# A change to a kernel

A Trainium2 kernel in raw Bass. Each change is traced through the code before it is run; then its result is given, and at the end why.

## The inputs

From the reference program:

~~~python
D_MODEL = 2048
BATCH = 1
SEQ = 256
DEPTH = 1
HEAD_DIM = 64
N_HEADS_SWA = 16
N_KV_SWA = 2
N_HEADS_FOX = 16
WINDOW = 128
BLOCK = 128
D_FF = 5632
CONV_WIDTH = 3
EPS = 1e-6
D_SWA = N_HEADS_SWA * HEAD_DIM
D_KV_SWA = N_KV_SWA * HEAD_DIM
D_FOX = N_HEADS_FOX * HEAD_DIM
D_MIX = D_SWA + D_FOX
D_IN = D_SWA + 2 * D_KV_SWA + 3 * D_FOX + N_HEADS_FOX
CTX_LEN = 256
GRID_W = 64
N_Q_HEADS = D_MODEL // (2 * HEAD_DIM)
N_KV_HEADS = N_Q_HEADS // 4
ATTN_WIDTH = N_Q_HEADS * HEAD_DIM
KV_WIDTH = N_KV_HEADS * HEAD_DIM
POOL_WINDOWS = (2, 4, 8, 16)
POOL_GROUPS = len(POOL_WINDOWS)
POOL_WIDTH = D_MODEL - ATTN_WIDTH
POOL_GROUP_DIM = POOL_WIDTH // POOL_GROUPS
MIX_WIDTH = ATTN_WIDTH + POOL_WIDTH
IN_WIDTH = ATTN_WIDTH + 2 * KV_WIDTH + POOL_WIDTH
D_FF_2 = 4 * D_MODEL
ROPE_BASE = 10000.0
N_MOD = 6
NEG_INF = -1e30
_drawn_inputs = setup_inputs
def setup_inputs(seed=0):
    out = dict(first_inputs(seed))
    for name, value in second_inputs(seed + 1).items():
        if name != "x":
            out[name + "_2"] = value
    return out
def setup_inputs(seed=0):
    import zlib
    import numpy as np
    out = dict(_drawn_inputs(seed))
    spreads = {}
    factors = {'conv_b': 3.515,
     'ctx_2': 6.005,
     'norm_attn_w_2': 8.0,
     'norm_mlp_w_2': 8.0,
     'b_ada_2': 2.928,
     'attn_sink_2': 8.0,
     'pool_scale_2': 4.858,
     'final_norm_w_2': 2.91}
    for name, (base, spread) in spreads.items():
        noise = np.random.default_rng([zlib.crc32(name.encode()), seed]).standard_normal(out[name].shape)
        drawn = base * np.exp(spread * noise) if base else spread * noise
        out[name] = __import__('jax').numpy.asarray(drawn.astype(out[name].dtype))
    for name, factor in factors.items():
        out[name] = (out[name] * factor).astype(out[name].dtype)
    return out
~~~

## The kernel

This version passes the check below. Parts that the changes do not touch are left out, as marked.

~~~python
from contextlib import ExitStack
import numpy as np
import concourse.bass as bass
from concourse import mybir
F32 = mybir.dt.float32
F32R = mybir.dt.float32r
ALU = mybir.AluOpType
ACT = mybir.ActivationFunctionType
AX_X = mybir.AxisListType.X
P = 128
TOK = 256
NB = TOK // P
D = 2048
# ... lines 14 to 16 left out
EPS = 1e-6
N = 512
CK = N // P
LOADK = 4
STEPK = 2
# ... lines 22 to 29 left out
W_IN2 = 2560
# ... lines 31 to 33 left out
GROUPS2 = 4
# ... lines 35 to 45 left out
PV = DH + 1
# ... lines 47 to 49 left out
FIRST_LOAD, FIRST_EVAC = {}, {}
_l = _e = 0
for _name, _n, _per in PHASES:
    FIRST_LOAD[_name], FIRST_EVAC[_name] = _l, _e
    _l += _n * _per
# ... lines 55 to 60 stand in the diff
    p = np.arange(P)[:, None]
    c = np.arange(TOK)[None, :]
# ... lines 63 to 84 left out
        lo, hi = np.clip(q - w // 2, 0, TOK), np.clip(q - w // 2 + w, 0, TOK)
        pool[:, g, :] = ((s >= lo) & (s < hi)) / (hi - lo).astype(np.float32) - (s == q)
    return t, np.ascontiguousarray(pool.reshape(NB, P, len(WINDOWS) * TOK).transpose(1, 0, 2))
def build(nc, a):
    ctx = ExitStack()
    base = (nc.sbuf_base + 63) // 64 * 64
    top = [base]
    at = {}
    def region(name, size):
        at[name] = top[0]
        top[0] += size
    KB_ = 1024
# ... lines 97 to 107 left out
    def place(name, shape, where, off=0, dt=F32):
        return nc.alloc_sbuf_tensor_at(name, shape, dt, offset=at[where] + off)
# ... lines 110 to 117 left out
    raw = place("raw", [P, 8, STEPK, N], "raw")
    w_hi = place("w_hi", [P, 4, STEPK, N], "whi", dt=F32R)
    w_lo = place("w_lo", [P, 4, STEPK, N], "wlo", dt=F32R)
    h_hi = place("h_hi", [P, KT, TOK], "h", dt=F32R)
    h_lo = place("h_lo", [P, KT, TOK], "h", 16 * KB_, F32R)
# ... lines 123 to 132 left out
    u_buf = place("u_buf", [P, NB, N], "tmp")
    conv = place("conv", [P, CK, TOK], "tmp", 4 * KB_)
# ... lines 135 to 157 left out
    pt2 = place("pt2", [P, 4, N], "tmp")
    tab2 = place("tab2", [P, C_END - C_MASK], "tmp", 8 * KB_)
# ... lines 160 to 165 stand in the diff
    junk = place("junk", [P, N], "tmp", 8 * KB_)
    stage = place("stage", [P, 7, P], "y", 4 * KB_)
    consts = small("consts", [P, P + 8])
    ident, qscale = consts[:, 0:P], consts[:, P:P + 8]
# ... lines 170 to 175 left out
    adac = small("adac", [P, 8, KT])
    silu = small("silu", [P, 2, KT])
    comb = small("comb", [P, KT])
# ... lines 179 to 181 left out
    ssq = small("ssq", [P, 8])
    xx = small("xx", [P, NB])
    dots = small("dots", [P, 2, NB, 4])
    sums = small("sums", [P, 4])
    unused = small("unused", [P, 1])
    rstd = small("rstd", [P, 4])
    rstdx = small("rstdx", [P, NB])
    rstdc = small("rstdc", [P, NB])
    sq = small("sq", [P, NB, 4])
# ... lines 191 to 203 left out
    G = ctx.enter_context(nc.psum_tensor("G", [P, 4, N], F32))
# ... lines 205 to 211 left out
    hi_ready, lo_ready, step_done = sem("hi_ready"), sem("lo_ready"), sem("step_done")
    bank_evac = sem("bank_evac")
    turned, up_read = sem("turned"), sem("up_read")
# ... lines 215 to 221 left out
    squared, mean_ready, root_ready, rstd_ready = sem("squared"), sem("mean_ready"), sem("root_ready"), sem("rstd_ready")
    xn_act, xn_dve, prep_turned, tmp_act, tmp_dve, prep_hi, h_ready = (
        sem("xn_act"), sem("xn_dve"), sem("prep_turned"), sem("tmp_act"), sem("tmp_dve"), sem("prep_hi"), sem("h_ready"))
    x_new, crossed, block_done = sem("x_new"), sem("crossed"), sem("block_done")
    vchain = sem("vchain")
    row_full, x_again, ctx_in, tab1_in, tab2_in, pool_in, final_in = (
        sem("row_full"), sem("x_again"), sem("ctx_in"), sem("tab1_in"), sem("tab2_in"), sem("pool_in"), sem("final_in"))
# ... lines 229 to 238 left out
    g_turned, g_copied, g_stored = sem("g_turned"), sem("g_copied"), sem("g_stored")
# ... lines 240 to 248 left out
    w_ada = tiles(a["w_ada_2"][0])
    def tokens(t):
# ... lines 251 to 267 stand in the diff
        return src.rearrange("p (g d) -> p g d", d=DH).unsqueeze(2).broadcast_to([P, n, 2, DH])
# ... lines 269 to 275 left out
    NARROW = 7
# ... lines 277 to 436 left out
    def _(act):
# ... lines 438 to 440 left out
        def square(src, total, out=junk):
            if taken[0]:
                act.wait_ge(squared, taken[0])
            act.activation(out[:], src, ACT.Square, accum_out=total).then_inc(squared, 1)
            taken[0] += 1
# ... lines 446 to 454 stand in the diff
            def scale(q):
                cols = slice(q * UCOLS, q * UCOLS + UCOLS)
                act.activation(dst[:, 0, cols], src[:, 0, cols], ACT.Copy, scale=r(q)).then_inc(xn_act, 1)
            return scale
        def high(name, q, gain, hi, k0=0):
# ... lines 460 to 468 left out
        def high_shifted(name, q, gain, shift, hi):
            act.wait_ge(prep_turned, PREP[name] + q + 1)
            if q >= 2:
                act.wait_ge(h_ready, PREP[name] + q - 1)
            for j in range(2):
                k = 2 * q + j
                ins = act.activation(split_tmp(q)[:, TOK * j:TOK * j + TOK], bank(q)[:, TOK * j:TOK * j + TOK], ACT.Identity,
                                     scale=gain[:, k:k + 1], bias=shift[:, k:k + 1])
# ... lines 477 to 487 stand in the diff
                if s + k < STEPS:
                    hi(s + k, d)
        def body(s, d=0, post=None, n=8):
            his(s + 3, 3, d)
            if post:
                post[0]()
            his(s + 6, 1, d)
            if post:
                post[1]()
            his(s + 7, n - 4, d)
        def evac(dst, parity, func=ACT.Copy, width=N, s=None, d=0, scaled=False):
# ... lines 499 to 505 left out
        s0 = 2 * FIRST_LOAD["in1"]
# ... lines 507 to 534 left out
        s0 = 2 * FIRST_LOAD["in1"]
# ... lines 536 to 608 left out
        s0 = 2 * FIRST_LOAD["out1"]
        scale = scale_rows(o1, o1, lambda q: rstd[:, q // 4 * NB:q // 4 * NB + 1])
# ... lines 611 to 647 left out
        def begin(s, high, scale=lambda q: None):
# ... lines 649 to 687 left out
        def y_squares(c):
            act.wait_ge(bank_evac, FIRST_EVAC["down1c"] + 2 * c + 2)
            squares(c, lambda b: y[:, b, c * N:c * N + N])
            act.wait_ge(crossed, c + 1)
            squares(c, lambda b: y[:, b, c * N:c * N + N], sums=dots[:, 0])
        def ctx_squares(g):
            squares(g, lambda b: cx[:, b, g * N:g * N + N], sums=sqc)
        ctx_scale = scale_rows(cx, cx, lambda q: rstdc[:, 0:1])
        def down_body(s, c):
# ... lines 697 to 729 stand in the diff
            if g == "a":
# ... lines 731 to 748 left out
            for c in range(1, 4):
                if n == 6:
# ... lines 751 to 772 stand in the diff
            dst = q2t[:, 4 * g:4 * g + 2, :] if g < 2 else k2t[:, 2 * (g - 2), :].rearrange("p (a n) -> p a n", a=2)
            act.activation(dst, tt((7 + g) % 2)[:, 0:2, :], ACT.Copy).then_inc(qk_act, 1)
# ... lines 775 to 825 left out
        s0 = 2 * FIRST_LOAD["out2"]
        for q in range(4):
            high("out2", q, None, h_hi)
        for q in range(4, UNITS):
            hi(s0 + q - 1)
            high("out2", q, gains[:, POOL_S:], h_hi, 8)
# ... lines 832 to 847 stand in the diff
                act.wait_ge(turned, u + 1 + du)
                act.wait_ge(a_ready, u + du)
                act.activation(conv[:], tt(0), ACT.Square).then_inc(up_read, 1)
            return square, lambda: None
        def group2(s, u, d, du, begun=False, last=False):
            for c in range(4):
                if c == 0 and begun:
                    his(s + 8, 3)
                else:
                    body(s + 8 * c, d, post2(u + c - 1, du) if c else None)
                up_evac(c, s + 8 * c + 8, d, ACT.Relu)
            for c in range(4):
                body(s + 32 + 8 * c, d, None if c else post2(u + 3, du))
                if last and c:
                    new_squares("final")(c - 1)
        group2(s0, u0, 0, 0, begun=True)
        with act.Fori(0, GROUPS2 - 2) as g:
# ... lines 865 to 875 stand in the diff
    @block.vector
    def _(dve):
        chain = [0]
        def link(ins):
            chain[0] += 1
            ins.then_inc(vchain, 1)
            dve.wait_ge(vchain, chain[0])
        def lo(s, d=0, width=N):
# ... lines 884 to 891 stand in the diff
        def ada_op(run, k, d=0, dt=0):
# ... lines 893 to 913 left out
        def ada_finish(q):
            dve.wait_ge(ada_summed, q + 2)
            part, bufs = ADA_ORDER[q]
            dve.tensor_tensor(adac[:, part, :], T[:, 3, 0:KT], bada[:, KT * part:KT * part + KT], ALU.add)
            if len(bufs) == 2:
# ... lines 919 to 934 stand in the diff
                cols = slice(q * UCOLS, q * UCOLS + UCOLS)
                for b in blocks:
                    ins = dve.tensor_scalar(dst[:, b, cols], src[:, b, cols], r(q, b), None, ALU.mult)
                ins.then_inc(xn_dve, 1)
            return scale
        def low(name, q, gain, hi, lo_out, k0=0):
            dve.wait_ge(prep_hi, PREP[name] + q + 1)
            if gain is None:
                ins = dve.tensor_tensor(pair_of(lo_out, q), bank(q), pair_of(hi, q).bitcast(F32), ALU.subtract)
            else:
                for j in range(2):
                    k = 2 * q + j
                    ins = dve.scalar_tensor_tensor(out=lo_out[:, k, :], in0=bank(q)[:, TOK * j:TOK * j + TOK],
# ... lines 948 to 953 stand in the diff
        dve.memset(ones_col[:], 1.0)
        dve.wait_ge(pre_turned, 1)
        dve.tensor_copy(premix[:], G[:, 3, 0:KT]).then_inc(pre_ready, 1)
        dve.wait_ge(pre_ready, 1)
        s0 = 2 * FIRST_LOAD["in1"]
# ... lines 959 to 1104 left out
        scale = scale_rows(o1, o1, lambda q, b: rstd[:, q // 4 * NB + b:q // 4 * NB + b + 1])
# ... lines 1106 to 1110 left out
        s0 = 2 * FIRST_LOAD["out1"]
# ... lines 1112 to 1124 left out
        def weighed(c, b):
            dve.tensor_tensor(y[:, b, c * N:c * N + N], G[:, 2 * (c % 2) + b, :], row[:, c * N:c * N + N],
                              ALU.mult).then_inc(bank_evac, 1)
# ... lines 1128 to 1145 left out
        def residual(q, z=None):
            cols = slice(q * UCOLS, q * UCOLS + UCOLS)
            for b in range(NB):
                src = y[:, b, cols] if z is None else z(b)
                ins = dve.scalar_tensor_tensor(out=x[:, b, cols], in0=src, scalar=rstd[:, b:b + 1], in1=x[:, b, cols],
                                               op0=ALU.mult, op1=ALU.add)
            ins.then_inc(x_new, 1)
# ... lines 1153 to 1176 left out
        def body(s, d=0, post=None, n=8, adas=(), k0=0):
            adas = list(adas)
            for k in range(k0, n):
                lo(s + 3 + k, d)
                if post and k == 2:
                    post[0]()
                elif post and k == 3:
                    post[1]()
                elif not post or k >= 4:
                    left = n - k if not post else n - max(k, 4)
                    for _ in range(-(-len(adas) // left)):
                        ada_op(*adas.pop(0))
# ... lines 1189 to 1211 left out
        def down_evac(c, e, d=0):
            dve.wait_ge(step_done, e + d)
            for b in range(NB):
                dve.tensor_tensor(y[:, b, c * N:c * N + N], y[:, b, c * N:c * N + N], G[:, 2 * (c % 2) + b, :],
                                  ALU.add).then_inc(bank_evac, 1)
# ... lines 1217 to 1231 stand in the diff
            if c == 1:
                los(s + 3, 3)
# ... lines 1234 to 1238 left out
            elif c == 2:
                los(s + 3, 3)
# ... lines 1241 to 1256 stand in the diff
            link(dve.tensor_tensor(dst[:], dst[:], gains[:, norm:norm + KT], ALU.mult))
        tile = 0
        for g, n, run_up, run_down, fin_up, fin_down in (("a", 8, 4, 5, None, 1), ("b", 8, 7, 8, 2, 3),
# ... lines 1260 to 1280 left out
            for c in range(4):
# ... lines 1282 to 1286 left out
                if n == 8 or c < 3:
# ... lines 1288 to 1322 stand in the diff
            cols = slice(DH * first, DH * (first + heads))
# ... lines 1324 to 1326 left out
            for s in range(2):
                ins = dve.tensor_tensor(rot5[:, :, :, s, :], qk5[:, :, :, 1 - s, :],
# ... lines 1329 to 1337 left out
        s0 = 2 * FIRST_LOAD["in2"]
# ... lines 1339 to 1381 left out
        s0 = 2 * FIRST_LOAD["out2"]
# ... lines 1383 to 1387 left out
        for c in range(4):
            if c == 0:
# ... lines 1390 to 1396 stand in the diff
                for b in range(NB):
# ... lines 1398 to 1416 stand in the diff
                dve.tensor_copy(a_hi[:, 4 * c:4 * c + 4, :], conv[:]).then_inc(a_first, 1)
                dve.wait_ge(a_first, u + 1 + du)
                dve.tensor_tensor(a_lo[:, 4 * c:4 * c + 4, :], conv[:], a_hi[:, 4 * c:4 * c + 4, :].bitcast(F32),
                                  ALU.subtract).then_inc(a_ready, 1)
            return lambda: None, split
        def group2(s, u, d, du, first=0, dk=0, dt=0, begun=False, last=False):
# ... lines 1423 to 1427 left out
            for c in range(4):
# ... lines 1429 to 1434 left out
                elif c < 3:
                    down_evac(c, s + 32 + 8 * c + 8, d)
                    dve.wait_ge(bank_evac, FIRST_EVAC["mlp2"] + 16 * GROUPS2 - 8 + 2 * c + 2)
                    gated(c)
# ... lines 1439 to 1454 stand in the diff
            ins = dve.tensor_tensor(x[:, :, cols], x[:, :, cols], y[:, :, cols], ALU.add)
            if c < 3:
                ins.then_inc(x_new, 1)
# ... lines 1458 to 1460 left out
        def weighed_out(cols, blocks):
            n = blocks.stop - blocks.start
            if cols.start == 0:
                dve.wait_ge(final_in, 16)
            dve.tensor_tensor(y[:, blocks, cols], x[:, blocks, cols],
                              final_row[:, cols].unsqueeze(1).broadcast_to([P, n, N]), ALU.mult)
        def g_row(half):
            dve.wait_ge(row_full, 64)
            dve.wait_ge(row_summed, half + 1)
            for c in (2 * half, 2 * half + 1):
                ins = dve.tensor_tensor(row[:, c * N:c * N + N], row[:, c * N:c * N + N], T[:, 2 + c % 2, :], ALU.add)
            ins.then_inc(row_added, 1)
            dve.wait_ge(row_added, half + 1)
        s0, u0 = 2 * FIRST_LOAD["mlp2"], UP0["mlp2"]
        dve.wait_ge(y_zero, 2)
        group2(s0, u0, 0, 0, begun=True)
# ... lines 1477 to 1484 stand in the diff
    @block.tensor
    def _(pe):
        def step(s, parity, acts, kt, first, last, ready=None, d=0, width=N):
            pe.wait_ge(hi_ready, s + 1 + d)
# ... lines 1489 to 1496 stand in the diff
                        ah, al = hi[:, kt + j, b * P:b * P + P], lo[:, kt + j, b * P:b * P + P]
# ... lines 1498 to 1502 left out
        def steps(s, k0, k1, parity, acts, ready, e=None, d=0, de=0, per=8, width=N):
            if k0 == 0 and e is not None and not (isinstance(e, int) and e <= 0):
                pe.wait_ge(bank_evac, e + de)
            for k in range(k0, k1):
                step(s + k, parity, acts, STEPK * k, k == 0, k == per - 1, ready(k), d, width)
        def prepped(name):
            return lambda k: (h_ready, PREP[name] + k + 1)
        H, A = [(h_hi, h_lo)], [(a_hi, a_lo)]
# ... lines 1511 to 1529 left out
        def begin(name, src, s, parity, ready):
            turns(name, src, 0, 3)
            steps(s, 0, 1, parity, H, ready)
            turns(name, src, 3, 5)
            steps(s, 1, 2, parity, H, ready)
            turns(name, src, 5, 7)
            steps(s, 2, 3, parity, H, ready)
            turns(name, src, 7, 8)
        def last_steps(s, acts, kt, ready):
# ... lines 1539 to 1542 left out
            for b in range(NB):
                for k in range(2):
                    for j in range(STEPK):
# ... lines 1546 to 1551 left out
                        mm = pe.matmul(G[:, 2 + b, :], al, wh, start=False, stop=last)
                    if b == 1:
# ... lines 1554 to 1559 stand in the diff
                               ones_col[:], start=True, stop=True)
            if q == 0 or c == len(accs(q)) - 1:
                mm.then_inc(ada_summed, 1)
# ... lines 1563 to 1584 left out
        s0, r = 2 * FIRST_LOAD["in1"], prepped("in1")
# ... lines 1586 to 1705 left out
        s0, e0, r = 2 * FIRST_LOAD["out1"], FIRST_EVAC["out1"], prepped("out1")
# ... lines 1707 to 1724 left out
        for g, n, fin_up, fin_down in (("a", 8, None, 1), ("b", 8, 2, 3), ("c", 6, None, 4)):
# ... lines 1726 to 1728 left out
            def ready(k, u0=u0):
                return a_ready, u0 + k + 1
# ... lines 1731 to 1746 left out
            with pe.Fori(0, n // 2 - 2) as i:
# ... lines 1748 to 1765 stand in the diff
        pe.wait_ge(bank_evac, e0 + 4)
# ... lines 1767 to 1844 left out
        s0, e0, r = 2 * FIRST_LOAD["out2"], FIRST_EVAC["out2"], prepped("out2")
        for q, more in enumerate(((4,), (5, 6), (7,))):
            steps(s0, q, q + 1, 0, H, r)
            for m in more:
                mix(m)
# ... lines 1850 to 1857 stand in the diff
                pe.wait_ge(row_added, half)
            for c in range(2):
# ... lines 1860 to 1862 left out
        s0, e0, u0, r = 2 * FIRST_LOAD["mlp2"], FIRST_EVAC["mlp2"], UP0["mlp2"], prepped("up2")
        def group2(s, e, u, d=0, de=0, du=0, begun=2, last=False):
            def ready(k):
                return a_ready, u + k // 2 + 1 + du
            if begun == 2:
                steps(s, 0, 2, 0, H, r, e - 2, d, de)
            for c in range(4):
# ... lines 1870 to 1874 left out
                turn_up(u + c, e + 2 * c + 2, d, du, de)
# ... lines 1876 to 1886 stand in the diff
    ctx.close()
# ... lines 1888 to 1905 left out
~~~

## The check

Each version is built for the chip and then run in the instruction-level simulator with its race detector on. The run must end, and the outputs must be finite and agree with the reference within bounds. A version can fail by a data race, a semaphore race, a deadlock, NaN or inf, wrong values, a read of memory that it has not written, or a refusal by the build. The simulator fills memory that was never written with NaN and refuses most reads of bytes that still belong to an earlier tile. The race detector takes semaphore waits and drains, with what follows from them, as order. Queue order serves between TensorE's matmuls and transposes, except in the row-tile case below; on another engine it does not order a compute instruction's write after an earlier compute instruction's read, whatever the distance. It also counts as data races, when nothing orders them, two engines on one PSUM bank and 32-partition quadrant, reads included; two matmuls from different row tiles of one tiling mode into one bank and quadrant; and two Pool instructions in which different Q7 cores both read or both write the same 16 partitions, the cores being counted from each operand's start partition. A wait on an engine's compute instruction covers its earlier compute instructions. Most reads of SBUF or PSUM bytes last written under another tensor's name are refused, padding included.

## Change 1, to the kernel above

~~~diff
--- before.py
+++ after.py
@@ -55,6 +55,16 @@
     _e += 2 * _n + (2 if _name == "in2" else 0)
 LOADS = _l
 STEPS = 2 * LOADS
+IN2, OUT2, UP2 = (2 * FIRST_LOAD[n] for n in ("in2", "out2", "mlp2"))
+SLOT = {s: s % 4 for s in range(STEPS)}
+SLOT |= {IN2 - 6 + k: ("in2", k) for k in range(2)} | {IN2 + 4 + k: ("in2", k) for k in range(2)}
+SLOT |= {UP2 - 8 + k: ("act", k) for k in range(4)} | {UP2 + 4 + k: ("act", k) for k in range(2)}
+SLOT |= {STEPS - 8 + k: ("h", k) for k in range(4)}
+BEFORE, _last = {}, {}
+for _s in range(STEPS):
+    BEFORE[_s] = _last.get(SLOT[_s])
+    _last[SLOT[_s]] = _s
+PARTS = ((0, 0), (0, 1), (0, 2), (1, 0), (1, 1), (1, 2), (0, 3), (1, 3))
 UP0 = {"up1a": 0, "up1b": 8, "up1c": 16, "mlp2": 22}
 def constants():
     t = np.zeros((P, C_END), np.float32)
@@ -160,6 +170,11 @@
     rot = place("rot", [P, 20, DH], "tmp", 13 * KB_)
     MASK2, COS2, SIN2 = 0, C_COS - C_MASK, C_SIN - C_MASK
     dup1 = place("dup1", [P, NB, 2, 2, DH], "x")
+    in2_spare = ([place("in2_hi0", [P, STEPK, N], "act", 12 * KB_, F32R)[:], place("in2_hi1", [P, STEPK, N], "ada", 20 * KB_, F32R)[:]],
+                 [place("in2_lo0", [P, STEPK, N], "act", 28 * KB_, F32R)[:],
+                  place("in2_lo1", [P, NB, W_IN2], "ada", dt=F32R)[:, :, 0:N]])
+    act_spare = place("act_hi", [P, 4, STEPK, N], "act", dt=F32R), place("act_lo", [P, 4, STEPK, N], "act", 16 * KB_, F32R)
+    h_spare = place("spare_hi", [P, 4, STEPK, N], "h", dt=F32R), place("spare_lo", [P, 4, STEPK, N], "h", 16 * KB_, F32R)
     dup2 = place("dup2", [P, 2 * NB, KV2, 2, DH], "tmp")
     cx = p2[:, :, N:]
     final_row = place("final_row", [P, D], "ada")
@@ -251,17 +266,30 @@
         return t[0].rearrange("(b p) n -> p b n", p=P)
     C_C, C_CTX, PRE_MIX, GRP, PRE_FFN, NORM_A, NORM_M, POOL_S = [16 * i for i in range(8)]
     PREP = {"in1": 0, "out1": 8, "up1": 16, "in2": 24, "ctx": 32, "out2": 40, "up2": 48}
-    NORMED = {"out1": 0, "ctx": 8, "in2": 16, "up2": 24}
+    NORMED = {"out1": 0, "ctx": 8, "in2": 16, "up2": 20}
     SHIFTED = {"in2": 0, "ctx": 8, "up2": 16}
     X_NEW = {"up1": 0, "in2": 8, "out2": 16, "final": 21}
-    STAT = {"in1": 0, "out1a": 1, "out1b": 2, "y1": 3, "up1": 4, "ctx": 5, "y2": 6, "in2": 7, "up2": 8, "final": 9}
-    SQUARED = {"in1": 8, "out1a": 12, "out1b": 16, "y1": 24, "up1": 32, "ctx": 48, "y2": 55, "in2": 56, "up2": 64, "final": 72}
+    STAT = {"in1": 0, "out1a": 1, "out1b": 2, "y1": 3, "up1": 4, "ctx": 5, "y2_0": 6, "in2_0": 7, "y2_1": 8, "in2_1": 9,
+            "up2_0": 10, "up2_1": 11, "final_0": 12, "final_1": 13}
+    SQUARED = {"in1": 8, "out1a": 12, "out1b": 16, "y1": 24, "up1": 32, "ctx": 44, "y2_0": 53, "in2_0": 54, "y2_1": 55,
+               "in2_1": 56, "up2_0": 63, "up2_1": 64, "final_0": 71, "final_1": 72}
     UNITS = 8
     UCOLS = 2 * P
     def bank(q):
         return T[:, q % 4, :]
     def split_tmp(q):
         return conv[:, 2 * (q % 2):2 * (q % 2) + 2, :].rearrange("p a b -> p (a b)")
+    def halves(s):
+        kind, k = SLOT[s] if isinstance(SLOT[s], tuple) else ("w", SLOT[s])
+        if kind == "in2":
+            return in2_spare[0][k], in2_spare[1][k]
+        hi, lo = {"w": (w_hi, w_lo), "act": act_spare, "h": h_spare}[kind]
+        return hi[:, k], lo[:, k]
+    def part_of(t, u):
+        b, c = PARTS[u]
+        return t[:, 4 * c:4 * c + 4, b * P:b * P + P]
+    def split_part(u):
+        return conv[:, 2 * (u % 2):2 * (u % 2) + 2, :].rearrange("p a (c n) -> p (a c) n", n=P)
     def pair_of(t, q):
         return t[:, 2 * q:2 * q + 2, :].rearrange("p a b -> p (a b)")
     def twice(src, n):
@@ -446,9 +474,9 @@
         def squares(g, src, out=junk, sums=sq):
             for b in range(NB):
                 square(src(b), sums[:, b, g:g + 1], out)
-        def root(name, at=0):
+        def root(name, at=0, n=NB):
             act.wait_ge(mean_ready, STAT[name] + 1)
-            act.activation(ssq[:, 4 + at:4 + at + NB], ssq[:, at:at + NB], ACT.Sqrt).then_inc(root_ready, 1)
+            act.activation(ssq[:, 4 + at:4 + at + n], ssq[:, at:at + n], ACT.Sqrt).then_inc(root_ready, 1)
         def sqrt_table():
             act.activation(unused[:], ones_col[:], ACT.Sqrt)
         def scale_rows(src, dst, r):
@@ -477,11 +505,22 @@
             ins.then_inc(tmp_act, 1)
             act.wait_ge(tmp_act, SHIFTED[name] + q + 1)
             act.activation(pair_of(hi, q), split_tmp(q), ACT.Copy).then_inc(prep_hi, 1)
+        def high_part(name, u, gain, shift):
+            act.wait_ge(prep_turned, PREP[name] + u + 1)
+            if u >= 2:
+                act.wait_ge(h_ready, PREP[name] + u - 1)
+            for j in range(4):
+                k = 4 * PARTS[u][1] + j
+                ins = act.activation(split_part(u)[:, j, :], bank(u)[:, P * j:P * j + P], ACT.Identity,
+                                     scale=gain[:, k:k + 1], bias=shift[:, k:k + 1])
+            ins.then_inc(tmp_act, 1)
+            act.wait_ge(tmp_act, SHIFTED[name] + u + 1)
+            act.activation(part_of(h_hi, u), split_part(u), ACT.Copy).then_inc(prep_hi, 1)
         def hi(s, d=0, width=N):
             act.wait_ge(raw_full[s % 8], 32 * (s // 8 + 1) + d * 4)
-            if s >= 4:
-                act.wait_ge(step_done, s - 3 + d)
-            act.activation(w_hi[:, s % 4, :, 0:width], raw[:, s % 8, :, 0:width],
+            if BEFORE[s] is not None:
+                act.wait_ge(step_done, BEFORE[s] + 1 + d)
+            act.activation(halves(s)[0][:, :, 0:width], raw[:, s % 8, :, 0:width],
                            ACT.Copy).then_inc(hi_ready, 1)
         def his(s, n, d=0):
             for k in range(n):
@@ -697,33 +736,31 @@
             if c == 1:
                 his(s + 3, 3)
                 y_squares(0)
-                his(s + 6, 3)
+                act.wait_ge(ctx_in, 16)
+                hi(s + 6)
+                ctx_squares(0)
+                hi(s + 7)
+                ctx_squares(1)
+                hi(s + 8)
             elif c == 2:
-                act.wait_ge(ctx_in, 16)
                 hi(s + 3)
-                ctx_squares(0)
+                ctx_squares(2)
                 hi(s + 4)
-                ctx_squares(1)
+                ctx_squares(3)
                 hi(s + 5)
                 y_squares(1)
+                root("ctx")
                 hi(s + 6)
-                ctx_squares(2)
-                hi(s + 7)
-                ctx_squares(3)
-                hi(s + 8)
-            else:
-                hi(s + 3)
-                root("ctx")
-                hi(s + 4)
                 act.wait_ge(rstd_ready, STAT["ctx"] + 1)
                 for q in range(4):
                     ctx_scale(q)
-                hi(s + 5)
-                y_squares(2)
-                hi(s + 6)
+                hi(s + 7)
                 for q in range(4, UNITS):
                     ctx_scale(q)
-                hi(s + 7)
+                hi(s + 8)
+            else:
+                his(s + 3, 3)
+                y_squares(2)
         tile = 0
         for g, n in zip("abc", UPS1):
             s0, u0 = 2 * FIRST_LOAD["up1" + g], UP0["up1" + g]
@@ -751,22 +788,43 @@
                     down_body(s0 + per * c, c)
                 else:
                     body(s0 + per * c, n=per)
-        act.wait_ge(bank_evac, FIRST_EVAC["in2"] - 1)
-        square(y[:, 0, 3 * N:4 * N], sq[:, 0, 3:4])
-        act.wait_ge(crossed, 4)
-        square(u_buf[:, 0, :], dots[:, 0, 0, 3:4])
-        act.wait_ge(bank_evac, FIRST_EVAC["in2"])
-        square(y[:, 1, 3 * N:4 * N], sq[:, 1, 3:4])
-        act.wait_ge(crossed, 5)
-        square(u_buf[:, 1, :], dots[:, 0, 1, 3:4])
-        root("y2")
-        root("in2")
-        scale = scale_rows(x, y, lambda q: rstdx[:, 0:1])
-        act.wait_ge(rstd_ready, STAT["in2"] + 1)
-        def in2_scale(q):
-            act.wait_ge(x_new, X_NEW["in2"] + q + 1)
-            scale(q)
-        begin(2 * FIRST_LOAD["in2"], lambda q: high_shifted("in2", q, comb, adac[:, 0, :], h_hi), in2_scale)
+        def y2_squares(b):
+            act.wait_ge(bank_evac, FIRST_EVAC["in2"] - 1 + b)
+            square(y[:, b, 3 * N:4 * N], sq[:, b, 3:4])
+            act.wait_ge(crossed, 4 + b)
+            square(u_buf[:, b, :], dots[:, 0, b, 3:4])
+        def in2_scale(u):
+            cols = slice(PARTS[u][1] * N, PARTS[u][1] * N + N)
+            act.wait_ge(x_new, X_NEW["in2"] + u + 1)
+            act.activation(y[:, 0, cols], x[:, 0, cols], ACT.Copy, scale=rstdx[:, 0:1]).then_inc(xn_act, 1)
+        def in2_high(u):
+            high_part("in2", u, comb, adac[:, 0, :])
+        y2_squares(0)
+        root("y2_0", 0, 1)
+        hi(IN2)
+        root("in2_0", 0, 1)
+        act.wait_ge(rstd_ready, STAT["in2_0"] + 1)
+        in2_scale(0)
+        in2_scale(1)
+        in2_high(0)
+        hi(IN2 + 1)
+        in2_scale(2)
+        y2_squares(1)
+        in2_high(1)
+        hi(IN2 + 2)
+        root("y2_1", 1, 1)
+        in2_high(2)
+        root("in2_1", 1, 1)
+        his(IN2 + 3, 2)
+        in2_high(3)
+        hi(IN2 + 5)
+        in2_scale(6)
+        in2_high(4)
+        in2_high(5)
+        in2_high(6)
+        hi(IN2 + 6)
+        in2_high(7)
+        hi(IN2 + 7)
         s0 = 2 * FIRST_LOAD["in2"]
         def turned_qk(g):
             act.wait_ge(qk_turned, 7 + g + 1)
@@ -832,16 +890,38 @@
         for c in range(4):
             if c == 0:
                 his(s0 + 7, 4)
+            elif c < 3:
+                body(s0 + 8 * c)
             else:
-                if c == 3:
-                    sqrt_table()
-                body(s0 + 8 * c, n=7 if c == 3 else 8)
+                sqrt_table()
+                his(s0 + 8 * c + 3, 5)
+            if c:
                 new_squares("out2")(c - 1)
-        for b in range(NB):
-            act.wait_ge(x_new, X_NEW["out2"] + 3 + b + 1)
+        def x_square(name, b):
+            act.wait_ge(x_new, X_NEW[name] + 3 + b + 1)
             square(x[:, b, 3 * N:4 * N], sq[:, b, 3:4])
-        root("up2")
-        begin(2 * FIRST_LOAD["mlp2"], lambda q: high_shifted("up2", q, comb, adac[:, 3, :], h_hi))
+        def up2_high(u):
+            high_part("up2", u, comb, adac[:, 3, :])
+        x_square("out2", 0)
+        root("up2_0", 0, 1)
+        up2_high(0)
+        hi(UP2)
+        up2_high(1)
+        hi(UP2 + 1)
+        up2_high(2)
+        hi(UP2 + 2)
+        x_square("out2", 1)
+        root("up2_1", 1, 1)
+        hi(UP2 + 3)
+        up2_high(3)
+        hi(UP2 + 4)
+        up2_high(4)
+        hi(UP2 + 5)
+        up2_high(5)
+        up2_high(6)
+        hi(UP2 + 6)
+        up2_high(7)
+        hi(UP2 + 7)
         s0, u0 = 2 * FIRST_LOAD["mlp2"], UP0["mlp2"]
         def post2(u, du):
             def square():
@@ -865,11 +945,9 @@
             group2(s0 + 64, u0 + 4, g * 64, g * 4)
         group2(s0 + 64 * (GROUPS2 - 1), u0 + 4 * (GROUPS2 - 1), 0, 0, last=True)
         for b in range(NB):
-            act.wait_ge(x_new, X_NEW["final"] + 3 + b + 1)
-            square(x[:, b, 3 * N:4 * N], sq[:, b, 3:4])
-        root("final")
-        act.wait_ge(rstd_ready, STAT["final"] + 1)
-        for b in range(NB):
+            x_square("final", b)
+            root(f"final_{b}", b, 1)
+            act.wait_ge(rstd_ready, STAT[f"final_{b}"] + 1)
             for c in (1, 3):
                 act.activation(y[:, b, c * N:c * N + N], y[:, b, c * N:c * N + N], ACT.Copy,
                                scale=rstdx[:, b:b + 1]).then_inc(out_act, 1)
@@ -884,8 +962,9 @@
             if s >= STEPS:
                 return
             dve.wait_ge(hi_ready, s + 1 + d)
-            dve.tensor_tensor(w_lo[:, s % 4, :, 0:width], raw[:, s % 8, :, 0:width],
-                              w_hi[:, s % 4, :, 0:width].bitcast(F32), ALU.subtract).then_inc(lo_ready, 1)
+            whole, rest = halves(s)
+            dve.tensor_tensor(rest[:, :, 0:width], raw[:, s % 8, :, 0:width],
+                              whole[:, :, 0:width].bitcast(F32), ALU.subtract).then_inc(lo_ready, 1)
         def los(s, n, d=0):
             for k in range(n):
                 lo(s + k, d)
@@ -919,16 +998,17 @@
                 dve.tensor_tensor(adac[:, 6 + part, :], T[:, 3, KT:2 * KT], bada[:, KT * part:KT * part + KT], ALU.add)
             dve.memset(ones_again[:], 1.0).then_inc(ada_col, 1)
             dve.wait_ge(ada_col, q + 1)
-        def root(name, dst, width=D, at=0, parts=slice(0, 4), keep=None, sums=sq, meanwhile=None):
-            k, cols = STAT[name], slice(at, at + NB)
+        def root(name, dst, width=D, at=0, parts=slice(0, 4), keep=None, sums=sq, meanwhile=None, blocks=slice(0, NB)):
+            k, n = STAT[name], blocks.stop - blocks.start
+            cols = slice(at, at + n)
             dve.wait_ge(squared, SQUARED[name])
             raw_sums = ssq[:, cols] if keep is None else keep
-            link(dve.tensor_reduce(raw_sums, sums[:, :, parts], AX_X, ALU.add))
+            link(dve.tensor_reduce(raw_sums, sums[:, blocks, parts], AX_X, ALU.add))
             dve.tensor_scalar(ssq[:, cols], raw_sums, 1.0 / width, EPS, ALU.mult, ALU.add).then_inc(mean_ready, 1)
             if meanwhile is not None:
                 meanwhile()
             dve.wait_ge(root_ready, k + 1)
-            dve.reciprocal(dst, ssq[:, 4 + at:4 + at + NB]).then_inc(rstd_ready, 1)
+            dve.reciprocal(dst, ssq[:, 4 + at:4 + at + n]).then_inc(rstd_ready, 1)
             dve.wait_ge(rstd_ready, k + 1)
         def scale_rows(src, dst, r, blocks=(1,)):
             def scale(q):
@@ -948,6 +1028,9 @@
                                                    scalar=gain[:, k - k0:k - k0 + 1], in1=hi[:, k, :].bitcast(F32),
                                                    op0=ALU.mult, op1=ALU.subtract)
             ins.then_inc(h_ready, 1)
+        def low_part(name, u):
+            dve.wait_ge(prep_hi, PREP[name] + u + 1)
+            dve.tensor_tensor(part_of(h_lo, u), split_part(u), part_of(h_hi, u).bitcast(F32), ALU.subtract).then_inc(h_ready, 1)
         def low_shifted(name, q, hi, lo_out):
             dve.wait_ge(prep_hi, PREP[name] + q + 1)
             dve.tensor_tensor(pair_of(lo_out, q), split_tmp(q), pair_of(hi, q).bitcast(F32), ALU.subtract).then_inc(h_ready, 1)
@@ -1217,15 +1300,15 @@
         def times_row(c):
             if c == 0:
                 dve.wait_ge(row_full, 32)
-            dve.wait_ge(squared, SQUARED["up1"] + (2, 10, 18)[c])
+            dve.wait_ge(squared, SQUARED["up1"] + (2, 14, 18)[c])
             cols = slice(c * N, c * N + N)
             dve.tensor_tensor(y[:, :, cols], y[:, :, cols], row[:, cols].unsqueeze(1).broadcast_to([P, NB, N]),
                               ALU.mult).then_inc(crossed, 1)
             dve.wait_ge(crossed, c + 1)
             for b in range(NB):
                 cross(c, b, y[:, b, cols])
-        def cross(c, b, z):
-            link(dve.tensor_tensor_reduce(out=conv[:, 0:2, :].rearrange("p a b -> p (a b)"), in0=z, in1=x[:, b, c * N:c * N + N],
+        def cross(c, b, z, out=conv[:, 0:2, :].rearrange("p a b -> p (a b)")):
+            link(dve.tensor_tensor_reduce(out=out, in0=z, in1=x[:, b, c * N:c * N + N],
                                           scale=2.0, scalar=0.0, op0=ALU.mult, op1=ALU.add,
                                           accum_out=dots[:, 1, b, c:c + 1]))
         def down_body(s, c):
@@ -1241,16 +1324,17 @@
                 times_row(1)
                 dve.wait_ge(g_turned, 1)
                 dve.tensor_copy(grow[:], T[0:16, 3, 0:P]).then_inc(g_copied, 1)
-                los(s + 6, 3)
-            else:
-                lo(s + 3)
                 root("ctx", rstdc[:], sums=sqc)
-                los(s + 4, 2)
-                times_row(2)
                 lo(s + 6)
-                for q in range(UNITS):
+                for q in range(4):
                     ctx_scale(q)
                 lo(s + 7)
+                for q in range(4, UNITS):
+                    ctx_scale(q)
+                lo(s + 8)
+            else:
+                los(s + 3, 3)
+                times_row(2)
         ctx_scale = scale_rows(cx, cx, lambda q, b: rstdc[:, b:b + 1])
         def combine(dst, norm, part):
             link(dve.tensor_scalar(dst[:], adac[:, part, :], 1.0, None, ALU.add))
@@ -1288,35 +1372,77 @@
                     down_evac(c, s0 + per * c + per)
                 if c == 0 and fin_down is not None:
                     ada_finish(fin_down)
-        for b in range(NB):
+        def y2_sum(b):
             if b == 0:
                 dve.wait_ge(block_done, 2)
             else:
-                dve.wait_ge(step_done, 2 * FIRST_LOAD["in2"])
+                dve.wait_ge(step_done, IN2)
             dve.tensor_tensor(y[:, b, 3 * N:4 * N], y[:, b, 3 * N:4 * N], G[:, 2 + b, :], ALU.add).then_inc(bank_evac, 1)
             dve.wait_ge(bank_evac, FIRST_EVAC["in2"] - NB + b + 1)
             dve.tensor_tensor(u_buf[:, b, :], y[:, b, 3 * N:4 * N], row[:, 3 * N:4 * N], ALU.mult).then_inc(crossed, 1)
             dve.wait_ge(crossed, 3 + b + 1)
-            cross(3, b, u_buf[:, b, :])
-        root("y2", rstd[:, 0:NB])
-        dve.wait_ge(squared, SQUARED["in2"])
-        r = rstd[:, 0:NB]
-        link(dve.tensor_reduce(sums[:], dots[:].rearrange("p k b c -> p (k b) c"), AX_X, ALU.add))
-        for more in (sums[:, NB:2 * NB], xx[:]):
-            for b in range(NB):
-                ins = dve.scalar_tensor_tensor(out=sums[:, b:b + 1], in0=sums[:, b:b + 1], scalar=r[:, b:b + 1],
-                                               in1=more[:, b:b + 1], op0=ALU.mult, op1=ALU.add)
-            link(ins)
-        dve.tensor_scalar(ssq[:, 0:NB], sums[:, 0:NB], D * EPS, 1.0 / D, ALU.max, ALU.mult).then_inc(mean_ready, 1)
-        dve.wait_ge(root_ready, STAT["in2"] + 1)
-        dve.reciprocal(rstdx[:], ssq[:, 4:4 + NB]).then_inc(rstd_ready, 1)
-        dve.wait_ge(rstd_ready, STAT["in2"] + 1)
-        def in2_rows(q):
-            residual(q, (lambda b: u_buf[:, b, (q - 6) * UCOLS:(q - 5) * UCOLS]) if q >= 6 else None)
-            dve.wait_ge(x_new, X_NEW["in2"] + q + 1)
-            in2_scale(q)
-        in2_scale = scale_rows(x, y, lambda q, b: rstdx[:, b:b + 1])
-        begin(2 * FIRST_LOAD["in2"], in2_rows, lambda q: low_shifted("in2", q, h_hi, h_lo))
+        def y2_cross(b):
+            cross(3, b, u_buf[:, b, :], G[:, 1, :])
+        def y2_root(b, meanwhile=None):
+            root(f"y2_{b}", rstd[:, b:b + 1], at=b, blocks=slice(b, b + 1), meanwhile=meanwhile)
+        def in2_root(b, meanwhile=None):
+            name, mine = f"in2_{b}", slice(b, b + 1)
+            dve.wait_ge(squared, SQUARED[name])
+            link(dve.tensor_reduce(sums[:].rearrange("p (k b) -> p k b", b=NB)[:, :, b], dots[:, :, b, :], AX_X, ALU.add))
+            for more in (sums[:, NB + b:NB + b + 1], xx[:, mine]):
+                link(dve.scalar_tensor_tensor(out=sums[:, mine], in0=sums[:, mine], scalar=rstd[:, mine],
+                                              in1=more, op0=ALU.mult, op1=ALU.add))
+            dve.tensor_scalar(ssq[:, mine], sums[:, mine], D * EPS, 1.0 / D, ALU.max, ALU.mult).then_inc(mean_ready, 1)
+            if meanwhile is not None:
+                meanwhile()
+            dve.wait_ge(root_ready, STAT[name] + 1)
+            dve.reciprocal(rstdx[:, mine], ssq[:, 4 + b:4 + b + 1]).then_inc(rstd_ready, 1)
+            dve.wait_ge(rstd_ready, STAT[name] + 1)
+        def in2_rows(u):
+            b, c = PARTS[u]
+            cols = slice(c * N, c * N + N)
+            z = y[:, b, cols] if c < 3 else u_buf[:, b, :]
+            dve.scalar_tensor_tensor(out=x[:, b, cols], in0=z, scalar=rstd[:, b:b + 1], in1=x[:, b, cols],
+                                     op0=ALU.mult, op1=ALU.add).then_inc(x_new, 1)
+            dve.wait_ge(x_new, X_NEW["in2"] + u + 1)
+            if b:
+                scale_part(u)
+        def scale_part(u):
+            b, c = PARTS[u]
+            cols = slice(c * N, c * N + N)
+            dve.tensor_scalar(y[:, b, cols], x[:, b, cols], rstdx[:, b:b + 1], None, ALU.mult).then_inc(xn_dve, 1)
+        def in2_low(u):
+            low_part("in2", u)
+        y2_sum(0)
+        y2_cross(0)
+        y2_root(0)
+        in2_root(0)
+        in2_rows(0)
+        lo(IN2)
+        in2_rows(1)
+        in2_low(0)
+        lo(IN2 + 1)
+        in2_rows(2)
+        y2_sum(1)
+        in2_low(1)
+        lo(IN2 + 2)
+        y2_cross(1)
+        y2_root(1, lambda: in2_low(2))
+        in2_root(1, lambda: lo(IN2 + 3))
+        in2_rows(3)
+        lo(IN2 + 4)
+        in2_rows(4)
+        in2_low(3)
+        lo(IN2 + 5)
+        in2_rows(5)
+        in2_rows(6)
+        in2_low(4)
+        in2_low(5)
+        in2_rows(7)
+        in2_low(6)
+        lo(IN2 + 6)
+        in2_low(7)
+        lo(IN2 + 7)
         cos = tab2[:, COS2:COS2 + 2 * DH].rearrange("p (b d) -> p b d", b=NB)
         sin = tab2[:, SIN2:SIN2 + 2 * DH].rearrange("p (b r s d) -> p b r s d", b=NB, r=2, s=2)
         def rotate(b, first, heads, done):
@@ -1390,7 +1516,7 @@
                 los(s0 + 7, 4)
                 dve.wait_ge(row_full, 48)
             else:
-                los(s0 + 8 * c + 3, 7 if c == 3 else 8)
+                los(s0 + 8 * c + 3, 5 if c == 3 else 8)
             cols = slice(c * N, c * N + N)
             if c < 3:
                 dve.wait_ge(step_done, s0 + 8 * c + 8)
@@ -1398,19 +1524,45 @@
                     weighed(c, b)
                 dve.wait_ge(bank_evac, FIRST_EVAC["out2"] + 2 * c + 2)
                 dve.tensor_tensor(x[:, :, cols], x[:, :, cols], y[:, :, cols], ALU.add).then_inc(x_new, 1)
+        combine(comb, NORM_M, 4)
+        def x_sum(b):
+            cols = slice(3 * N, 4 * N)
+            if b == 0:
+                dve.wait_ge(block_done, 3)
             else:
-                combine(comb, NORM_M, 4)
-                for b in range(NB):
-                    if b == 0:
-                        dve.wait_ge(block_done, 3)
-                    else:
-                        dve.wait_ge(step_done, s0 + 32)
-                    weighed(c, b)
-                    dve.wait_ge(bank_evac, FIRST_EVAC["out2"] + 6 + b + 1)
-                    dve.tensor_tensor(x[:, b, cols], x[:, b, cols], y[:, b, cols], ALU.add).then_inc(x_new, 1)
-        root("up2", rstdx[:])
-        begin(2 * FIRST_LOAD["mlp2"], scale_rows(x, y, lambda q, b: rstdx[:, b:b + 1], (0, 1)),
-              lambda q: low_shifted("up2", q, h_hi, h_lo))
+                dve.wait_ge(step_done, UP2)
+            weighed(3, b)
+            dve.wait_ge(bank_evac, FIRST_EVAC["out2"] + 6 + b + 1)
+            dve.tensor_tensor(x[:, b, cols], x[:, b, cols], y[:, b, cols], ALU.add).then_inc(x_new, 1)
+        def up2_low(u):
+            low_part("up2", u)
+        x_sum(0)
+        root("up2_0", rstdx[:, 0:1], blocks=slice(0, 1))
+        scale_part(0)
+        scale_part(1)
+        scale_part(2)
+        up2_low(0)
+        lo(UP2)
+        up2_low(1)
+        lo(UP2 + 1)
+        up2_low(2)
+        lo(UP2 + 2)
+        x_sum(1)
+        root("up2_1", rstdx[:, 1:2], at=1, blocks=slice(1, 2), meanwhile=lambda: lo(UP2 + 3))
+        scale_part(3)
+        scale_part(4)
+        up2_low(3)
+        lo(UP2 + 4)
+        scale_part(5)
+        up2_low(4)
+        lo(UP2 + 5)
+        scale_part(6)
+        up2_low(5)
+        scale_part(7)
+        up2_low(6)
+        lo(UP2 + 6)
+        up2_low(7)
+        lo(UP2 + 7)
         def post2(u, c, du):
             def split():
                 dve.wait_ge(up_read, u + 1 + du)
@@ -1439,16 +1591,6 @@
                     weighed_out(cols, slice(0, NB))
                 else:
                     gated(c)
-                    for b in range(NB):
-                        if b == 0:
-                            dve.wait_ge(block_done, 4)
-                        else:
-                            dve.wait_ge(step_done, STEPS)
-                        weighed(c, b)
-                        dve.wait_ge(bank_evac, FIRST_EVAC["mlp2"] + 16 * GROUPS2 - 1 + b)
-                        dve.tensor_tensor(x[:, b, cols], x[:, b, cols], y[:, b, cols], ALU.add).then_inc(x_new, 1)
-                        dve.wait_ge(x_new, X_NEW["final"] + 3 + b + 1)
-                        weighed_out(cols, slice(b, b + 1))
         def gated(c):
             cols = slice(c * N, c * N + N)
             link(dve.tensor_tensor(y[:, :, cols], y[:, :, cols], row[:, cols].unsqueeze(1).broadcast_to([P, NB, N]), ALU.mult))
@@ -1477,8 +1619,18 @@
         with dve.Fori(0, GROUPS2 - 2) as g:
             group2(s0 + 64, u0 + 4, g * 64, g * 4, 8, g * 8, g * 4)
         group2(s0 + 64 * (GROUPS2 - 1), u0 + 4 * (GROUPS2 - 1), 0, 0, 8 * (GROUPS2 - 1), last=True)
-        root("final", rstdx[:])
         for b in range(NB):
+            cols = slice(3 * N, 4 * N)
+            if b == 0:
+                dve.wait_ge(block_done, 4)
+            else:
+                dve.wait_ge(step_done, STEPS)
+            weighed(3, b)
+            dve.wait_ge(bank_evac, FIRST_EVAC["mlp2"] + 16 * GROUPS2 - 1 + b)
+            dve.tensor_tensor(x[:, b, cols], x[:, b, cols], y[:, b, cols], ALU.add).then_inc(x_new, 1)
+            dve.wait_ge(x_new, X_NEW["final"] + 3 + b + 1)
+            weighed_out(cols, slice(b, b + 1))
+            root(f"final_{b}", rstdx[:, b:b + 1], at=b, blocks=slice(b, b + 1))
             for c in (0, 2):
                 dve.tensor_scalar(y[:, b, c * N:c * N + N], y[:, b, c * N:c * N + N], rstdx[:, b:b + 1], None,
                                   ALU.mult).then_inc(out_ready, 1)
@@ -1489,8 +1641,9 @@
             pe.wait_ge(lo_ready, s + 1 + d)
             if ready is not None:
                 pe.wait_ge(*ready)
+            whole, rest = halves(s)
             for j in range(STEPK):
-                wh, wl = w_hi[:, s % 4, j, 0:width], w_lo[:, s % 4, j, 0:width]
+                wh, wl = whole[:, j, 0:width], rest[:, j, 0:width]
                 for n, (hi, lo) in enumerate(acts):
                     for b in range(NB):
                         out = G[:, 2 * (parity if n == 0 else 1) + b, 0:width]
@@ -1554,6 +1707,58 @@
                         mm.then_inc(step_done, 1)
                 if b == 0:
                     mm.then_inc(block_done, 1)
+        def block_steps(s, ks, b, parity, acts, last, ready=None, between=lambda k: None):
+            hi, lo = acts
+            for k in ks:
+                if b == 0:
+                    pe.wait_ge(hi_ready, s + k + 1)
+                    pe.wait_ge(lo_ready, s + k + 1)
+                if ready is not None:
+                    pe.wait_ge(*ready(k))
+                whole, rest = halves(s + k)
+                for j in range(STEPK):
+                    ah, al = (t[:, STEPK * k + j, b * P:b * P + P] for t in (hi, lo))
+                    out = G[:, 2 * parity + b, :]
+                    pe.matmul(out, ah, whole[:, j, :], start=k == 0 and j == 0, stop=False)
+                    pe.matmul(out, ah, rest[:, j, :], start=False, stop=False)
+                    mm = pe.matmul(out, al, whole[:, j, :], start=False, stop=k == last and j == STEPK - 1)
+                if b == 1:
+                    mm.then_inc(step_done, 1)
+                elif k == last:
+                    mm.then_inc(block_done, 1)
+                between(k)
+        def last_chunk(s, n, acts, e, ready, between=lambda k: None):
+            pe.wait_ge(bank_evac, e)
+            block_steps(s, range(n), 0, 1, acts, n - 1, ready)
+            block_steps(s, range(n), 1, 1, acts, n - 1, None, between)
+        def turn_part(name, u):
+            b, c = PARTS[u]
+            if name == "in2" and b == 0:
+                pe.wait_ge(xn_act, NORMED[name] + c + 1)
+            elif name == "in2":
+                pe.wait_ge(xn_dve, NORMED[name] + c + 1)
+            else:
+                pe.wait_ge(xn_dve, NORMED[name] + u + 1)
+            if u >= 4:
+                pe.wait_ge(h_ready, PREP[name] + u - 3)
+            for j in range(4):
+                mm = pe.transpose(bank(u)[:, P * j:P * j + P], y[:, b, (4 * c + j) * P:(4 * c + j + 1) * P], ident)
+            mm.then_inc(prep_turned, 1)
+        def first_chunk(name, s, turned):
+            def part(b):
+                return lambda k: (h_ready, PREP[name] + PARTS.index((b, k // 2)) + 1)
+            def blocks(b, ks, *parts):
+                block_steps(s, ks, b, 0, H[0], 7, part(b))
+                for u in parts:
+                    turn_part(name, u)
+            blocks(0, (0, 1), *((2,) if turned < 3 else ()))
+            blocks(0, (2, 3))
+            blocks(0, (4,), 3)
+            blocks(0, (5,), 4, 5)
+            blocks(1, (0, 1), 6)
+            blocks(1, (2, 3), 7)
+            blocks(1, (4, 5))
+            steps(s, 6, 8, 0, H, lambda k: (h_ready, PREP[name] + UNITS))
         def ada_part(q, c, out):
             for t in range(KT):
                 mm = pe.matmul(out[:, t:t + 1], accs(q)[c][:, t // 8, (t % 8) * P:(t % 8 + 1) * P],
@@ -1748,18 +1953,18 @@
                 up_pair(s0 + 16, e0 + 4, u0 + 2, i * 16, i * 4, i * 2)
             up_pair(s0 + 8 * n - 16, e0 + 2 * n - 4, u0 + n - 2, 0, 0, 0, tail=True)
             for c in range(4):
-                steps(sd + per * c, 2 if c == 0 else 0, 4 if n == 6 and c == 3 else per, c % 2, A, ready, ed + 2 * (c - 1), per=per)
                 if n == 6 and c == 3:
-                    last_steps(sd + 22, A[0], 8, ready)
+                    pe.wait_ge(g_copied, 1)
+                    last_chunk(sd + 18, 6, A[0], ed + 4, ready, lambda k: turn_part("in2", k - 4) if k >= 4 else None)
+                else:
+                    steps(sd + per * c, 2 if c == 0 else 0, per, c % 2, A, ready, ed + 2 * (c - 1), per=per)
                 if c == 0 and fin_down is not None:
                     ada_sum(fin_down)
                 if c == 1 and g == "c":
                     pe.wait_ge(ada_col, 5)
                     pe.transpose(T[0:KT, 3, 0:P], adac[:, 2, :], ident).then_inc(g_turned, 1)
-        pe.wait_ge(g_copied, 1)
         s0, e0, r = 2 * FIRST_LOAD["in2"], FIRST_EVAC["in2"], prepped("in2")
-        begin("in2", y, s0, 0, r)
-        steps(s0, 3, 8, 0, H, r)
+        first_chunk("in2", s0, 2)
         for q in range(UNITS):
             turn("ctx", cx, q)
             step(s0 + 8 + q, 1, H, STEPK * q, q == 0, q == 7, None)
@@ -1850,8 +2055,7 @@
         steps(s0, 3, 8, 0, H, r)
         steps(s0 + 8, 0, 8, 1, H, r)
         steps(s0 + 16, 0, 8, 0, H, r, e0 + 2)
-        steps(s0 + 24, 0, 6, 1, H, r, e0 + 4)
-        last_steps(s0 + 30, H[0], 12, r)
+        last_chunk(s0 + 24, 8, H[0], e0 + 4, r, lambda k: turn_part("up2", k - 3) if 3 <= k < 6 else None)
         def row_sum(half):
             pe.wait_ge(ada_used, ADA_END[ADA_RUNS[ADA_LAST][0]])
             if half:
@@ -1876,11 +2080,12 @@
             for c in range(4):
                 if last and c < 2:
                     row_sum(c)
-                steps(s + 32 + 8 * c, 2 if c == 0 else 0, 6 if last and c == 3 else 8, c % 2, A, ready, e + 8 + 2 * (c - 1), d, de)
-            if last:
-                last_steps(s + 62, A[0], 12, ready)
-        begin("up2", y, s0, 0, r)
-        group2(s0, e0, u0, begun=3)
+                if last and c == 3:
+                    last_chunk(s + 56, 8, A[0], e + 12, ready)
+                else:
+                    steps(s + 32 + 8 * c, 2 if c == 0 else 0, 8, c % 2, A, ready, e + 8 + 2 * (c - 1), d, de)
+        first_chunk("up2", s0, 3)
+        group2(s0, e0, u0, begun=8)
         with pe.Fori(0, GROUPS2 - 2) as g:
             group2(s0 + 64, e0 + 16, u0 + 4, g * 64, g * 16, g * 4)
         group2(s0 + 64 * (GROUPS2 - 1), e0 + 16 * (GROUPS2 - 1), u0 + 4 * (GROUPS2 - 1), last=True)
~~~

### Trace

1. Hunks in order.
- Constants: `SLOT` and `BEFORE` replace `s % 4` and the fixed `s - 3` wait; `PARTS` is new.
- Places: spare weight slots in regions act, ada and h.
- Tables: `NORMED`, `STAT` and `SQUARED` are renumbered. Helpers `halves`, `part_of` and `split_part` are added.
- ACT: `root` gains `n`. `high_part` is new, and `hi` uses `halves`. down1c bodies 1 to 3, the in2 transition, the out2 tail, the up2 transition and the final loop are reordered.
- DVE: `lo`, `root` and `low_part` change. `times_row` gets new counts, and `cross` gets a PSUM junk output `G[:, 1, :]`. The in2, up2 and final sequences are per block.
- PE: `step` uses `halves`. `block_steps`, `last_chunk`, `turn_part` and `first_chunk` are new, and four call sites change.

2. Do the `squared` counts agree? From 32, `y_squares(0)` gives 36. Four ctx squares give 44, which is `SQUARED["ctx"]`. `y_squares(1)` gives 48, and its first pair stands at 46 = 32+14. `y_squares(2)` gives 52, first pair 50 = 32+18. Then come 53, 54, 55, 56 for y2/in2. The out2 chunks bring 62, then 63 and 64. The final adds six to reach 70, then 71 and 72. All match the table.

3. `xn_act`: after ctx it is 16, and in2 scales u=0,1,2,6 on ACT, reaching 20. `xn_dve`: u=3,4,5,7 also reach 20. `NORMED["up2"]` is 20, and up2 then takes 21 to 28 from `scale_part` in order 0..7. The `x_new` order in in2 is 0..7. These fit.

4. Are eight slots live at once in `last_chunk`? For out2, UP2-8..-5 take act slots 0..3 and UP2-4..-1 take w slots whose `BEFORE` is UP2-12..-9, all from chunk 2. For down1c, IN2-6 and IN2-5 are spare, and IN2-4..-1 depend on IN2-8, -7, -10 and -9. None depends on the chunk's own first pass. The act bytes at 12 KB are k-tiles 12..15, which group c (12 tiles) does not use. The ada layout is partly left out; the in2_lo1 shape covers only columns 0:N, beside `cx` if `p2` has that base.

5. `y2_cross` writes `G[:, 1, :]`, an SBUF×SBUF instruction with fp32 PSUM output, which the Trainium skill's PSUM page allows for VectorE. Does PE touch bank 1 meanwhile? The last chunk uses banks 2 and 3. `blocks(1, ...)` in `first_chunk` first waits `h_ready` 24+3+1 = 28, from `in2_low(3)`, issued on DVE after `y2_cross(1)`. The earlier DVE read of bank 1 by `down_evac(2)` is covered by `dve.wait_ge(bank_evac, FIRST_EVAC["in2"] - NB + b + 1)`. Closed.

6. in2 transition. PE in pass b=1: after k=4 it turns u=0, which waits `xn_act` 17. ACT reaches `in2_scale(0)` after `hi(IN2)`, which needs step IN2-4 (k=2), already done. After k=5 `step_done` is IN2, so `y2_sum(1)` can run, and turn 1 needs `xn_act` 18, from before `in2_high(0)`. `blocks(0,(0,1),2)` needs `h_ready` 25 and weights IN2, IN2+1: present. Turn 2 needs `in2_scale(2)`: issued.

7. Still in2, `blocks(0, (4,), 3)`: the step k=4 waits `hi_ready` IN2+5. ACT issues `his(IN2 + 3, 2)`, which includes IN2+4, before `in2_high(3)`. DVE issues `lo(IN2 + 4)` before `in2_low(3)`. So k=4 runs, turn 3 gives `prep_turned` 28, and `in2_high(3)` passes. Then `hi(IN2 + 5)` (BEFORE IN2-5, done) feeds k=5, turns 4 and 5 follow, and `hi(IN2 + 6)` waits step IN2+2, from `blocks(1, (2, 3), 7)` with `h_ready` 29, given by `in2_low(4)`. `hi(IN2 + 7)` waits IN2+3 likewise. No cycle here.

8. up2 transition, first part. h_hi is still read by the out2 pass b=1, while `up2_high(0..2)` writes `part_of(h_hi, u)`, columns 0:128 only. Pass b=1 reads columns 128:256, and pass b=0 ended before the turns. Disjoint, so no race. Turns 0,1,2 follow k=3,4,5, and `prep_turned` reaches 48+3 = 51. `hi(UP2)`, `hi(UP2+1)` and `hi(UP2+2)` wait steps UP2-4, -3 and -2 (k=4,5,6). k=4 follows turn 0, which needs only `xn_dve` 21; fine. k=7 then frees `x_sum(1)`; `root("up2_1")` on ACT precedes `hi(UP2 + 3)`, and DVE signals `mean_ready` before `lo(UP2 + 3)`. That passes.

9. Does the k=4 arrangement of step 7 hold in up2 as well? The ACT lines are `hi(UP2 + 3)`, `up2_high(3)`, `hi(UP2 + 4)`. At `up2_high(3)` the first wait is `act.wait_ge(prep_turned, PREP[name] + u + 1)` = 52. At that moment `hi_ready` has reached at most UP2+4 (steps 0..UP2+3).

10. Who gives `prep_turned` its 52nd? With turned=3, PE runs `blocks(0, (0, 1))` with no turn, then `blocks(0, (2, 3))` (h_ready 50, from `up2_low(1)`, weights UP2+2 and UP2+3 present), then `blocks(0, (4,), 3)`. `blocks` calls `block_steps(...)` first and only afterwards `turn_part(name, u)`. In `block_steps` for k=4, b=0: `pe.wait_ge(hi_ready, s + k + 1)` = UP2+5. That increment comes only from `hi(UP2 + 4)`, which ACT has queued behind `up2_high(3)`.

11. Can something else break it? The earlier phases in1, out1, up1, in2, ctx and out2 give 8 each, 48; the out2 last chunk's lambda `if 3 <= k < 6` adds exactly three. No other turn precedes u=3. `hi_ready` is raised once per `hi`, and the ACT out2 tail ends with `his(s0 + 27, 5)`, through UP2-1, so no `hi` runs ahead. DVE is itself held in `up2_low(3)`, waiting `prep_hi` 52, before `lo(UP2 + 4)`, so `lo_ready` UP2+5 is missing too. ACT waits for PE and PE waits for ACT, on every schedule.

12. The remaining final part: `root(f"final_{b}")` alternates properly with ACT's `x_square` and `root`, and `rstd_ready` covers the y writes. The h slots for STEPS-8..-5 are written after the last ups. Neither matters once the cycle above is met.

13. Weighing: the counters, slots and bank 1 use close, and the left-out Pool and DMA lines stay unknown. The certain fault is the cycle at u=3 / k=4 of `first_chunk("up2", s0, 3)`, where in2 has its `hi` one place earlier. The forecast is a hang in the up2 transition.

Verdict before the run: it deadlocks (chance of passing: 4 in 100).

### Result

The version deadlocked.

~~~text
DeadlockException: Deadlock detected!
simulate(): machine quiescent with 18 timeline(s) still parked — deadlock:
  core 0 I-17091: parked on SemWait { wait: SyncWait { sync_type: semaphore, id: 120, ant_name: Some("hi_ready"), wait_mode: sem_ge_imm, wait_value: Some(445), wait_reg: None }, receive_overhead_ns: 12 }
  core 0 I-20462: parked on SemWait { wait: SyncWait { sync_type: semaphore, id: 121, ant_name: Some("lo_ready"), wait_mode: sem_ge_reg, wait_value: None, wait_reg: Some("SP_tmp_1493") }, receive_overhead_ns: 0 }
  core 0 I-2476: parked on SemWait { wait: SyncWait { sync_type: semaphore, id: 150, ant_name: Some("prep_turned"), wait_mode: sem_ge_imm, wait_value: Some(56), wait_reg: None }, receive_overhead_ns: 35 }
  core 0 I-5061: parked on SemWait { wait: SyncWait { sync_type: semaphore, id: 150, ant_name: Some("prep_turned"), wait_mode: sem_ge_imm, wait_value: Some(52), wait_reg: None }, receive_overhead_ns: 4 }
  core 0 I-8322: parked on SemWait { wait: SyncWait { sync_type: semaphore, id: 153, ant_name: Some("prep_hi"), wait_mode: sem_ge_imm, wait_value: Some(52), wait_reg: None }, receive_overhead_ns: 7 }
[cut]
~~~

## Trying a fix

Steps 9 to 11 found it: `hi_ready` 445 is UP2+5, `prep_turned` 52 is ACT in `up2_high(3)`, `prep_hi` 52 is DVE in `up2_low(3)`. The list is cut. `hi(UP2 + 5)` behind `up2_high(4)` repeats the cycle before turn 4; both splits must move ahead.

~~~diff
--- before.py
+++ after.py
@@ -914,8 +914,8 @@
         root("up2_1", 1, 1)
         hi(UP2 + 3)
+        hi(UP2 + 4)
         up2_high(3)
-        hi(UP2 + 4)
+        hi(UP2 + 5)
         up2_high(4)
-        hi(UP2 + 5)
         up2_high(5)
         up2_high(6)
@@ -1552,9 +1552,9 @@
         scale_part(3)
         scale_part(4)
+        lo(UP2 + 4)
         up2_low(3)
-        lo(UP2 + 4)
         scale_part(5)
+        lo(UP2 + 5)
         up2_low(4)
-        lo(UP2 + 5)
         scale_part(6)
         up2_low(5)
~~~

The early splits wait only for steps UP2-8 and UP2-7, which have ended, so k=4 releases turn 3, and k=5 releases turns 4 and 5. `hi(UP2 + 6)` then follows turn 6, and its step UP2+2 needs only `h_ready` 53. No count or place changes. The risk is a race or an overlap in the spare regions, or in left-out DMA and Pool lines, that the deadlock hid; a pass is somewhat likelier than not. Chance of passing: 62 in 100.

The patched version passed the check.

The run confirms that the up2 transition ends and the outputs agree; it was not run on a chip. The patch cures the fault: it adds no semaphore wait and keeps the whole change. `up2_high(3)` now also queues behind `hi(UP2 + 4)`. The forecast's "wait only for steps" is false: `hi` also waits for `raw_full`, and `lo` waits for `hi_ready`. Moving the UP2+4 splits alone was not run.

## Why change 1 failed

The rule comes from the code and the message: an engine's stream stops at an unmet wait, so a later increment in that stream cannot meet it. Before the change no transpose of this transition stood behind the k=4 matmuls on PE: `begin` ended its eight turns right after the k=2 matmuls. A chip would hang too; the Trainium skill's page on debugging hangs names unsatisfiable semaphore waits as a cause.

The trace in hindsight. The forecast of a deadlock was right. Step 10 decided it, with step 9 giving the ACT order and step 11 the DVE side. Step 1 has two slips without effect on the verdict: `low_part` is new, not changed, and five PE call sites change to the new helpers (three to `last_chunk`, two to `first_chunk`), not four. Steps 9 to 11 stopped at the first cycle and missed the one behind it, at `up2_high(4)` and `hi(UP2 + 5)`; the patched version has neither. The comparison with in2 holds: there `his(IN2 + 3, 2)` precedes `in2_high(3)`, and `hi(IN2 + 5)` precedes `in2_high(4)`. Step 4's layout of the ada region and step 13's Pool and DMA lines rested on left-out lines; the pass of the patched version makes them harmless to this check, and says nothing of a chip.

To carry over. When a change interleaves weight splits, transposes and matmuls over several engines, check for each transpose that no split needed by the matmuls ahead of it on PE stands, in its own engine's stream, behind work that waits for that transpose, directly or through another engine. Check each index, and each of two similar transitions, separately.
